# A change to a kernel

A Trainium2 kernel in Tile. Each change is traced through the code before it is run; then its result is given, and at the end why.

## The inputs

From the reference program:

~~~python
D_MODEL = 1024
BATCH = 1
SEQ = 1024
DEPTH = 1
SB_HEADS = 8
SB_HEAD_DIM = 64
SB_WIDTH = SB_HEADS * SB_HEAD_DIM
Q_BLOCK = 128
DN_HEADS = 4
DN_HEAD_DIM = 128
DN_WIDTH = DN_HEADS * DN_HEAD_DIM
CONV_K = 4
CHUNK = 64
N_EXPERTS = 16
N_GROUPS = 4
EXPERTS_PER_GROUP = N_EXPERTS // N_GROUPS
TOP_K = 2
D_EXPERT = 512
ROUTE_BLOCK = 128
DEEPNORM_ALPHA = (2 * DEPTH) ** 0.25
DEEPNORM_BETA = (8 * DEPTH) ** -0.25
LN_EPS = 1e-5
NORM_EPS = 1e-6
PROJ_SPLITS = (SB_WIDTH, SB_WIDTH, SB_WIDTH, DN_WIDTH, DN_WIDTH, DN_WIDTH, DN_WIDTH, DN_HEADS, DN_HEADS, D_MODEL, D_MODEL)
VALUE_COLS = (2, 5)
PROJ_WIDTH = sum(PROJ_SPLITS)
kernel_name = "stickbreak_gdn_gated_hybrid_moe"
_drawn_inputs = setup_inputs
def setup_inputs(seed: int = 0) -> dict:
    key = jax.random.key(seed)
    ks = jax.random.split(key, 20)
    f32 = jnp.float32
    L, D, E, F = DEPTH, D_MODEL, N_EXPERTS, D_EXPERT
    nrm = lambda k, shape: jax.random.normal(k, shape, f32)
    x = nrm(ks[0], (BATCH, SEQ, D))
    col_scale = jnp.concatenate([jnp.full((wd,), DEEPNORM_BETA if i in VALUE_COLS else 1.0, f32) for i, wd in enumerate(PROJ_SPLITS)])
    w_in = nrm(ks[1], (L, D, PROJ_WIDTH)) * (D ** -0.5) * col_scale
    conv_w = nrm(ks[2], (L, CONV_K, 3 * DN_WIDTH)) * (CONV_K ** -0.5)
    a_log = jnp.log(jax.random.uniform(ks[3], (L, DN_HEADS), f32, 1.0, 16.0))
    dt = jnp.exp(jax.random.uniform(ks[4], (L, DN_HEADS), f32, math.log(1e-3), math.log(1e-1)))
    dt_bias = dt + jnp.log(-jnp.expm1(-dt))
    onorm_g = 1.0 + 0.02 * nrm(ks[5], (L, DN_HEAD_DIM))
    w_br_a = nrm(ks[6], (L, SB_WIDTH, D)) * (SB_WIDTH ** -0.5) * DEEPNORM_BETA
    w_br_b = nrm(ks[7], (L, DN_WIDTH, D)) * (DN_WIDTH ** -0.5) * DEEPNORM_BETA
    w_o = nrm(ks[8], (L, D, D)) * (D ** -0.5) * DEEPNORM_BETA
    ln1_g = 1.0 + 0.02 * nrm(ks[9], (L, D))
    ln1_b = 0.01 * nrm(ks[10], (L, D))
    w_router = nrm(ks[11], (D, E)) * (D ** -0.5)
    router_bias = 0.01 * nrm(ks[12], (E,))
    w_gate = nrm(ks[13], (L, E, D, F)) * (D ** -0.5) * DEEPNORM_BETA
    w_up = nrm(ks[14], (L, E, D, F)) * (D ** -0.5) * DEEPNORM_BETA
    w_down = nrm(ks[15], (L, E, F, D)) * (F ** -0.5) * DEEPNORM_BETA
    ln2_g = 1.0 + 0.02 * nrm(ks[16], (L, D))
    ln2_b = 0.01 * nrm(ks[17], (L, D))
    return {"x": x, "w_in": w_in, "conv_w": conv_w, "a_log": a_log, "dt_bias": dt_bias, "onorm_g": onorm_g, "w_br_a": w_br_a, "w_br_b": w_br_b, "w_o": w_o, "ln1_g": ln1_g, "ln1_b": ln1_b, "w_router": w_router, "router_bias": router_bias, "w_gate": w_gate, "w_up": w_up, "w_down": w_down, "ln2_g": ln2_g, "ln2_b": ln2_b}
def setup_inputs(seed=0):
    import zlib
    import numpy as np
    out = dict(_drawn_inputs(seed))
    spreads = {}
    factors = {'onorm_g': 28.582, 'ln1_b': 4.713, 'router_bias': 3.047, 'ln2_g': 8.167, 'ln2_b': 16.442}
    for name, (base, spread) in spreads.items():
        noise = np.random.default_rng([zlib.crc32(name.encode()), seed]).standard_normal(out[name].shape)
        drawn = base * np.exp(spread * noise) if base else spread * noise
        out[name] = __import__('jax').numpy.asarray(drawn.astype(out[name].dtype))
    for name, factor in factors.items():
        out[name] = (out[name] * factor).astype(out[name].dtype)
    return out
~~~

## The kernel

This version passes the check below. Parts that the changes do not touch are left out, as marked.

~~~python
import math
from contextlib import ExitStack
import concourse.bass as bass
import concourse.tile as tile
from concourse import mybir
import concourse._compat as _compat
def _warn_once_fixed(msg, *args, **kwargs):
    kwargs.pop("level", None)
_compat.warn_once_per_call_stack = _warn_once_fixed
_compat.log.warn_once_per_call_stack = _warn_once_fixed
try:
    bass.log.warn_once_per_call_stack = _warn_once_fixed
except Exception:
    pass
FT = mybir.dt.float32
FR = mybir.dt.float32r
BF = mybir.dt.bfloat16
I32 = mybir.dt.int32
AF = mybir.ActivationFunctionType
OP = mybir.AluOpType
AX = mybir.AxisListType
P = 128
D = 1024
S = 1024
NB = S // P
KT = D // P
# ... lines 27 to 29 left out
NE = 16
FE = 512
# ... lines 32 to 40 left out
    for _, c in ap.ap[1:]:
# ... lines 42 to 71 left out
        for lst, wr in ((ins, False), (outs, True)):
# ... lines 73 to 77 left out
class Engine:
    def __init__(self, clk, name, real):
        self.clk, self.name, self.real = clk, name, real
    def __getattr__(self, op):
        fn = getattr(self.real, op)
        def call(*args, **kw):
            aps = [a for a in args if isinstance(a, bass.AP)]
            outs = [kw[k] for k in ("out", "accum_out") if isinstance(kw.get(k), bass.AP)]
            ins = [a for k, a in kw.items() if isinstance(a, bass.AP) and k not in ("out", "accum_out")]
# ... lines 87 to 95 left out
            if "dma" in op:
                cost = 128.0 * n * 4 / 330.0 + 150.0
                lat = LATI if kw.get("compute_op") is not None else LATD
                if eng == "G":
                    self.clk.eng["G"] = self.clk.eng.get("G", 0.0) + 1000.0
                eng = "D"
            elif eng == "T":
# ... lines 103 to 105 left out
                elif dt == FR:
                    cost = 0.427 * max(_free(o), 252)
                elif dt == FT:
# ... lines 109 to 111 left out
            elif eng == "V":
                fast = op in ("tensor_scalar", "tensor_copy", "memset")
                cost = 65.0 + n * (0.53 if fast else 1.05) * KV
            elif eng == "A":
# ... lines 116 to 127 left out
KA = 1.218
KP = 288.192
LATX = 83.495
LATD = 1873.998
LATI = 8000.0
NEW = 15
NER = 8
NM = 43
NL = 2
SPARE = 3
# ... lines 138 to 148 stand in the diff
DOWN = ((0, 0), (0, 1), (1, 0), (1, 1), (2, 0), (3, 0), (2, 1), (3, 1))
FILLS = (2, 1, 0, 2, 1, 0, 1, 0, 0, 1, 0, 1, 1, 1, 0, 1)
EARLY = 3
FIRSTF = (0, 0, 0, 2, 1, 0, 1, 1, 0, 1, 2, 1, 0, 1, 1, 1)
LA = 10
LB = 10
LC = 6
HOLD = 4
NH = 6
RES = 2
RESF = 3
def build(ctx, tc, x, w_in, conv_w, a_log, dt_bias, onorm_g, w_br_a, w_br_b, w_o, ln1_g, ln1_b,
          w_router, router_bias, w_gate, w_up, w_down, ln2_g, ln2_b, out, dbg=None, stop=None):
    nc = tc.nc
    clk = Clock()
    V, A, G, T, Q = (Engine(clk, n, e) for n, e in (("V", nc.vector), ("A", nc.scalar), ("G", nc.gpsimd),
                                                    ("T", nc.tensor), ("Q", nc.sync)))
    dbg = dbg or {}
    kp = ctx.enter_context(tc.tile_pool(name="consts", bufs=1))
    dp = ctx.enter_context(tc.tile_pool(name="dram", bufs=1, space=bass.MemoryType.DRAM))
    mp = ctx.enter_context(tc.tile_pool(name="slots", bufs=1, reuse_waits="tile"))
    few = ctx.enter_context(tc.tile_pool(name="few", bufs=3, reuse_waits="tile"))
    first = ExitStack()
    tp = first.enter_context(tc.tile_pool(name="small", bufs=3))
    pst = ExitStack()
    pool = {"ps": pst.enter_context(tc.tile_pool(name="psum", bufs=8, space=bass.MemoryType.PSUM))}
    class Slots:
        def __init__(self, pool, tag, width, count):
            self.width, self.open, self.base = width, [], {}
            self.add(pool, tag, count)
        def add(self, pool, tag, count):
            for i in range(count):
                place = [pool, f"{tag}{i}", None]
                self.open.append(place)
                self.get([P, self.width], place=place)
                place[2] = self.base.popitem()[1][1]
                self.open.append(place)
        def get(self, shape, dt=FT, name=None, place=None):
            place = place or min(self.open, key=lambda a: clk.ready(_span(a[2]), False))
            self.open.remove(place)
            pool, tag, _ = place
            t = pool.tile([P, self.width], dt, name=tag, tag=tag)
            _SAME[t.tensor.name] = tag
            v = t[:shape[0], :math.prod(shape[1:])]
            if len(shape) > 2:
                d = "abcd"[:len(shape) - 1]
                v = v.rearrange(f"p ({' '.join(d)}) -> p {' '.join(d)}", **dict(zip(d, shape[1:])))
            place[2] = t
            self.base[id(v)] = (place, v)
            return v
        def free(self, *views):
            for v in views:
                self.open.append(self.base.pop(id(v))[0])
    m4 = Slots(mp, "m", 1024, NM)
    m2 = Slots(mp, "h", 512, NH)
    new, drop = m4.get, m4.free
    def ps(shape, dt=FT, name="p", tag="ps"):
        return pool[tag].tile(shape, dt, name=name, tag=tag)
    def view(ap, off, dims):
        return bass.AP(tensor=ap.tensor, offset=ap.offset + off, ap=dims)
    def copy(o, i, scale=1.0):
        A.activation(o, i, AF.Copy, scale=scale)
    def lo_part(lo, src, hi):
        V.tensor_tensor(lo, src, hi.bitcast(FT), op=OP.subtract)
    def rsqrt_(o, src, n, mul, eps, post=None):
        t = tp.tile([P, n], FT, name="rs", tag="rs")
        V.tensor_scalar(t, src, mul, eps, op0=OP.mult, op1=OP.add)
# ... lines 216 to 218 left out
    def once(shape, dt=FT, name="c"):
        return tp.tile(list(shape), dt, name=name, tag=name, bufs=1)
    jp = new([P, P], I32, "jp")
    G.iota(jp, pattern=[[1, P]], base=0, channel_multiplier=-1)
    ident = kp.tile([P, P], FT, name="ident")
    V.tensor_scalar(ident, jp, 0.0, None, op0=OP.is_equal)
    uinc = once([P, P], name="uinc")
    V.tensor_scalar(uinc, jp, 0.0, None, op0=OP.is_ge)
    lstr = once([P, P], name="lstr")
    V.tensor_scalar(lstr, jp, 0.0, None, op0=OP.is_lt)
    ustr_b = kp.tile([P, P], BF, name="ustr_b")
    V.tensor_scalar(ustr_b, jp, 0.0, None, op0=OP.is_gt)
# ... lines 231 to 237 left out
    G.iota(pidx, pattern=[[0, 1]], base=0, channel_multiplier=1)
    cidx = new([P, P], I32, "cidx")
    G.iota(cidx, pattern=[[1, P]], base=0, channel_multiplier=0)
    lvl = []
    pbi = once([P, 4], I32, "pbi")
    pb = once([P, 4], name="pb")
# ... lines 244 to 255 left out
        V.tensor_tensor(m, m, uinc, op=OP.mult)
# ... lines 257 to 286 left out
    def need(k, halves=0):
        def short():
            j = busy[0]
            first_ = j is head[0] or urgent and not j[2]
            spare = 0 if first_ else RES if j[2] else RESF
# ... lines 292 to 296 left out
    def run_jobs(jobs, width, fillers=()):
        jobs = list(jobs)
        active = []
        fill = list(fillers)
# ... lines 301 to 345 left out
        def get(self, c0):
            if all(k != c0 for k, _ in self.ready):
                spare, self.spare = self.spare, 0
                for group in (self.order, self.raw):
                    for i, k in enumerate(group):
                        if (k if group is self.order else k[0]) == c0:
                            group.insert(0, group.pop(i))
                if all(k != c0 for k, _ in self.raw):
                    self.load()
                    self.raw.insert(0, self.raw.pop())
                self.split()
                self.spare = spare
            i = next(i for i, (k, _) in enumerate(self.ready) if k == c0)
            return self.ready.pop(i)[1]
# ... lines 360 to 375 left out
        T.matmul(pt, lh, rh, start=first, stop=False)
        T.matmul(pt, lh, rl, start=False, stop=False)
        T.matmul(pt, ll, rh, start=False, stop=last)
# ... lines 379 to 382 left out
        for half in range(2):
# ... lines 384 to 402 left out
    pt = ps([P, 48], name="pcw")
# ... lines 404 to 413 left out
    beta, g, egc, egd, last, negc = (sm(n) for n in ("beta", "g", "egc", "egd", "last", "negc"))
# ... lines 415 to 418 left out
        pt = ps([P, NB, 8], name="pba")
# ... lines 420 to 428 left out
        V.tensor_scalar(t1, t1, 1.0, None, op0=OP.add)
# ... lines 430 to 433 left out
        V.tensor_tensor(t1, t1, xa, op=OP.min)
        A.activation(t1, t1, AF.Exp)
        V.tensor_scalar(t2, t1, 2.0, None, op0=OP.add)
        V.reciprocal(t2, t2)
        V.tensor_tensor(t1, t1, t2, op=OP.mult)
        V.tensor_tensor(t2, t1, t1, op=OP.mult)
# ... lines 440 to 443 left out
        V.scalar_tensor_tensor(t3, t3, 2.0, t1, op0=OP.mult, op1=OP.mult)
        V.tensor_scalar(xa, xa, 0.0, None, op0=OP.max)
        V.tensor_tensor(t3, t3, xa, op=OP.add)
# ... lines 447 to 450 left out
        pt = ps([P, 3, HB * NB], name="pgc")
# ... lines 452 to 482 left out
        pt = ps([P, 4, P], name="pn")
# ... lines 484 to 492 left out
        for half in range(2):
# ... lines 494 to 508 left out
    def job_gdn(h):
# ... lines 510 to 529 left out
        for half in range(2):
            back(half, 0, kn)
            yield 0
        for half in range(2):
# ... lines 534 to 536 left out
        for half in range(2):
# ... lines 538 to 546 left out
        for half in range(2):
# ... lines 548 to 612 left out
        for li, m in enumerate(lvl):
            yield from need(1, 2)
            lt = new([P, NB, P], FT, "lt")
            V.tensor_tensor(lt, at, m[:, None, :].to_broadcast([P, NB, P]), op=OP.mult)
            yield R(X, lt)
            ys = []
            for half in range(2):
                py = ps([P, 4, P], name="py")
# ... lines 621 to 696 left out
        while h not in spilled:
# ... lines 698 to 707 left out
        for half in range(2):
# ... lines 709 to 769 left out
    def job_att(p):
# ... lines 771 to 774 left out
        def use_k(sl, pt):
            for i in range(2):
                src = pt[64 * i:64 * i + 64]
# ... lines 778 to 781 left out
        def use_q(sl, pt):
            for i in range(2):
                src = pt[64 * i:64 * i + 64]
# ... lines 785 to 792 left out
        units = [(i2, hd) for i2 in range(4) for hd in range(2)]
        am = {}
        def stage_a(u):
            i2, hd = u
            for tb in (2 * i2, 2 * i2 + 1):
# ... lines 798 to 810 left out
                G.affine_select(kt[:, n - P:n], kt[:, n - P:n], pattern=[[-1, P]], compare_op=OP.is_gt,
                                fill=1.0, base=0, channel_multiplier=1)
                G.affine_select(bt[:, n - P:n], bt[:, n - P:n], pattern=[[-1, P]], compare_op=OP.is_gt,
                                fill=0.0, base=0, channel_multiplier=1)
# ... lines 815 to 819 left out
        def stage_b(u):
# ... lines 821 to 829 left out
            def av(hi, lo, jp):
                vt = vst[hh, jp][:, :, hl, :]
                for part in (hi, lo):
                    for sb in range(2):
                        lst_ = jp == i2 and part is lo and sb == 1
                        if jp == i2 and sb == 1:
                            T.matmul(po[:, P:], vt[:, sb, :], part[:, 256:384], start=False, stop=lst_)
                        else:
                            T.matmul(po, vt[:, sb, :], part[:, 256 * sb:256 * sb + 256],
                                     start=(jp == 0 and part is hi and sb == 0), stop=lst_)
            for jp in range(i2 + 1):
                pt = ps([P, 512], name="paT")
                for sb in range(2):
                    s0 = (2 * jp + sb) * P
                    for tt in range(2):
# ... lines 845 to 850 left out
                        T.transpose(pt[:, o0:o0 + P], a[tt][:, s0:s0 + P], ident)
                w = 384 if jp == i2 else 512
                yield from need(0, 2)
                hi = m2.get([P, 512], FR, "ahi")
                lo = m2.get([P, 512], FR, "alo")
                copy(hi[:, :w], pt[:, :w])
                lo_part(lo[:, :w], pt[:, :w], hi[:, :w])
                yield 0
                if pend is not None:
                    yield R(pend[1])
                    av(*pend)
                    m2.free(*pend[:2])
# ... lines 863 to 867 left out
            m2.free(*pend[:2])
            t = tp.tile([P, 2 * P], FT, name="osum", tag="osum", bufs=2)
            r = slice(64 * hd, 64 * hd + 64)
            copy(t[r], po[64:])
            V.tensor_tensor(oa[r, 256 * i2:256 * i2 + 256], po[:64], t[r], op=OP.add)
            yield 0
        yield from stage_a(units[0])
        for i, u in enumerate(units):
            if i + 1 < len(units):
                yield from stage_a(units[i + 1])
# ... lines 878 to 880 left out
        drop(oa, *kh, *kl, *qs)
        if p % 2:
            drop(*(vst.pop((p // 2, b2)) for b2 in range(NB // 2)))
        if "oa" in dbg:
            Q.dma_start(dbg["oa"][p], oa)
    make = {"d": lambda i: job_decay(), "g": job_gdn, "v": job_v, "a": job_att}
    jobs = [make[j[0]](int(j[1])) for j in JOBS.split()]
    left = run_jobs(jobs, WIDTH, [[job_fill(), 0.0, False]])
    if stop == "att":
        return
# ... lines 891 to 897 stand in the diff
    rb, cw1, bw1 = (rc[:, i] for i in range(3))
    io16 = kp.tile([P, NE], FT, name="io16")
    ebase = kp.tile([1, NE], BF, name="ebase")
    pair = kp.tile([P, NB, 2, 2], FT, name="pair")
    ohs = kp.tile([P, NB + 1, NE], BF, name="ohs")
    cnt = kp.tile([1, NE], I32, name="cnt")
    gs8 = kp.tile([P, 2, 8], FT, name="gs8")
    oh0, slot0 = [], []
    tok2 = kp.tile([P, NB, 2], BF, name="tok2")
    ix0 = kp.tile([P, 2], I32, name="ix0")
    lnp = kp.tile([P, 2, KT], FT, name="lnp")
    def route_consts():
        Q.dma_start(wr, w_router.rearrange("(k p) e -> p k e", p=P))
        Q.dma_start(rb, view(router_bias, 0, [[0, P], [1, NE]]))
        for i, src in enumerate((ln1_g, ln1_b)):
            Q.dma_start(lnp[:, i, :], view(src, 0, [[1, P], [P, KT]]))
        G.iota(io16, pattern=[[1, NE]], base=0, channel_multiplier=0, allow_small_or_imprecise_dtypes=True)
        G.iota(ebase, pattern=[[S, NE]], base=0, channel_multiplier=0, allow_small_or_imprecise_dtypes=True)
        for j in range(2):
            G.iota(pair[:, :, j, 0], pattern=[[P, NB]], base=-S * j, channel_multiplier=1,
                   allow_small_or_imprecise_dtypes=True)
        oh0.append(m4.get([P, 1024]))
        oh0.append(oh0[0].bitcast(BF).rearrange("p (t s) -> p t s", t=NB))
        slot0.append(m2.get([P, 512]))
        G.iota(slot0[0][:, :2 * P], pattern=[[1, 2 * P]], base=-2 * S, channel_multiplier=0, allow_small_or_imprecise_dtypes=True)
        for t in range(NB):
            V.memset(tok2[:, t, 0:1], float(P * t - S))
        G.iota(tok2[:, :, 1], pattern=[[0, NB]], base=0, channel_multiplier=1, allow_small_or_imprecise_dtypes=True)
        V.memset(ohs[:, 0, :], 0.0)
        V.memset(gs8, -BIG)
        z = new([P, D], FT, "zero")
# ... lines 929 to 936 stand in the diff
            V.memset(li, 0.0)
            if j == 0:
                V.memset(li[:, :, 0], float(S))
            Q.dma_start(lst[j].rearrange("(p s) c -> p (s c)", p=P), li.rearrange("p s c -> p (s c)"))
            drop(li)
        wk = new([P, KT + 2, NE])
        t, cs = wk[:, :KT], wk[:, KT:]
        for dst, i in ((t, 1), (wr, 0)):
            V.tensor_tensor(dst, wr, lnp[:, i, :, None].to_broadcast([P, KT, NE]), op=OP.mult)
        for i, src in enumerate((wr, t)):
            V.tensor_reduce(cs[:, i], src.rearrange("p k e -> p e k"), axis=AX.X, op=OP.add)
        csum.append(wk)
    csum = []
    def route_sums():
        wk = csum.pop()
        pt = ps([P, 2, NE], name="pcs")
# ... lines 953 to 955 left out
    mg_d = dp.tile([KT, P, S], FT, name="mg_d")
# ... lines 957 to 969 left out
    def load_wo(k):
        raw = new([P, D], FT, "woraw")
# ... lines 972 to 978 left out
    def load_m(tb, k0=0, k1=KT):
        if tb not in mt:
            mt[tb] = new([P, KT, P]), new([P, KT, P], FR), new([P, KT, P], FR)
        Q.dma_start(mt[tb][0][:, k0:k1, :], view(mg_d, tb * P + k0 * P * S, [[S, P], [P * S, k1 - k0], [1, P]]))
    def split_m(tb, k0=0, k1=KT):
        raw, h, l = (t[:, k0:k1, :] for t in mt[tb])
        copy(h, raw)
# ... lines 986 to 988 left out
    def merge(d, sg):
# ... lines 990 to 994 left out
        for i in (1, 0):
            for half in range(2):
                sl = slice(512 * half, 512 * half + 512)
# ... lines 998 to 1028 left out
    def wo_half(tb, half, ks=range(KT)):
# ... lines 1030 to 1033 left out
    class Post:
# ... lines 1035 to 1038 left out
        def start(self):
            self.hx = m4.get([P, D])
            self.hT = m4.get([P, KT, P])
            self.sw = tp.tile([P, 8], FT, name="lnw", tag="lnw")
# ... lines 1043 to 1049 left out
        def stats(self):
            sw = self.sw
# ... lines 1052 to 1055 left out
        def turn(self, half, eng=None):
# ... lines 1057 to 1068 left out
        def choose(self):
            tb, w, sc, sw, rs, pl = self.tb, self.w, self.sc, self.sw, self.rs, self.pl
# ... lines 1071 to 1091 left out
            m1, m2, m3 = (w[:, 8, 4 * i:4 * i + 4] for i in range(3))
# ... lines 1093 to 1103 left out
            ix = tp.tile([P, 8], mybir.dt.uint32, name="ix", tag="ix")
# ... lines 1105 to 1125 left out
        def rank(self):
# ... lines 1127 to 1136 left out
            for j in range(2):
                V.scalar_tensor_tensor(jk, oh2[:, j], 1.0, ex, op0=OP.mult, op1=OP.mult,
                                       accum_out=sc[:, 24 + j:25 + j])
# ... lines 1140 to 1156 left out
            for j in range(2):
                V.scalar_tensor_tensor(jk, oh2[:, j], 1.0, pp_, op0=OP.mult, op1=OP.mult,
                                       accum_out=sc[:, 26 + j:27 + j])
# ... lines 1160 to 1195 left out
    while left and filling:
        next(left[0][0])
    ctx.enter_context(tc.manual_schedule())
    def late_fill(i, c0, acts):
        pair_ = w_fill.get(c0)
        h, l = (t.rearrange("p (k c) -> p k c", k=KT) for t in pair_)
        for half in range(2):
            sl = slice(half * 512, half * 512 + 512)
            pt = ps([P, 512], name="pj")
# ... lines 1205 to 1210 left out
            for _ in range(min(2, len(acts))):
                acts.pop(0)()
            t = m2.get([P, 512])
            copy(t, pt)
            A.dma_start(spill[i][:, sl], t)
            m2.free(t)
# ... lines 1217 to 1220 left out
    def act_split_o(i):
        oh[i], ol[i] = split_slot(oraw.pop(i))
    seq = (4, 5, 6, 7, 0, 1, 2, 3)
    acts = [w_mrg.load, lambda: first_g.extend(load_g(0)), w_mrg.load]
    for j, i in enumerate(seq):
        acts.append(lambda i=i: act_load_o(i))
# ... lines 1227 to 1231 left out
    acts += [lambda: [A.activation(t, t, AF.Sigmoid) for t in first_g], route_consts]
    for n, c0 in enumerate([c for c, _ in w_fill.ready + w_fill.raw] + w_fill.order):
# ... lines 1234 to 1236 left out
    tp = few
    late_pool = ctx.enter_context(tc.tile_pool(name="late", bufs=1, reuse_waits="tile"))
    m4.add(late_pool, "l", NL)
# ... lines 1240 to 1247 left out
    if stop == "merge":
        return
    for tb in range(2):
        load_m(tb, 7)
    for tb in range(2):
        split_m(tb, 7)
    for ks in (range(0, 7), (7,)):
        for tb in range(2):
            for half in range(2):
                wo_half(tb, half, ks)
# ... lines 1258 to 1268 stand in the diff
            if i < 8:
                fh, gu, kh = i // 4, (i // 2) % 2, i % 2
                q.dma_start(raw.rearrange("p (k c) -> p k c", k=4),
                            view(w_up if gu else w_gate, (e * D + 4 * kh * P) * FE + 256 * fh,
                                 [[FE, P], [P * FE, 4], [1, 256]]))
            else:
# ... lines 1275 to 1281 stand in the diff
            ehigh.append((k, h))
            epos[1] += 1
    def e_low():
        if ehigh:
            k, h = ehigh.pop(0)
            raw = eraw.pop(k)
            l = m4.get([P, 1024], FR)
            lo_part(l, raw, h)
            m4.free(raw)
# ... lines 1291 to 1296 stand in the diff
        e_ahead()
    g1 = bcast_row(ln1_g)
    b1 = bcast_row(ln1_b)
    def turns(*gens):
        gens = list(gens)
        while gens:
            for g in list(gens):
                if next(g, gens) is gens:
                    gens.remove(g)
                else:
                    yield
    def steps(gen, n=None):
        while n is None or n > 0:
            if next(gen, gen) is gen:
# ... lines 1311 to 1317 left out
    for tb in range(2):
        po[tb].start()
        for half in range(2):
# ... lines 1321 to 1323 left out
    for tb in range(2):
# ... lines 1325 to 1327 left out
    for tb in range(2, NB):
        cur, prev, late = po[tb], po[tb - 1], tb == NB - 1
        cur.start()
# ... lines 1331 to 1333 left out
        else:
            e_ahead()
        wo_half(tb, 0, range(3))
        if late:
# ... lines 1338 to 1343 left out
        cur.resid(0)
        if tb + 1 < NB:
            split_m(tb + 1)
        while normed:
            normed.pop(0).store(Q if late else A)
        if late:
# ... lines 1350 to 1392 left out
    xgs = [m4.get([P, D]) for _ in range(3)]
    for t in xgs:
        G.memset(t, 0.0)
    def gather(ix, t, src=None):
        G.indirect_dma_start(out=t, out_offset=None, in_=h_d if src is None else src,
                             in_offset=bass.IndirectOffsetOnAxis(ap=ix, axis=0),
                             bounds_check=S - 1, oob_is_err=False)
    e_ahead(12)
# ... lines 1401 to 1406 left out
    pz = [ps([P, 512], name="pz") for half in range(2)]
    for half in range(2):
        T.matmul(pz[half], ident, b1[:, 512 * half:512 * half + 512], start=True, stop=False)
    z.norm(0)
    dg = m2.get([P, P])
    copy(dg, ident, z.rs)
    ch = z.choose()
    for _ in range(4):
        next(ch)
    for half in range(2):
        sl = slice(512 * half, 512 * half + 512)
        T.matmul(pz[half], dg, z.hx[:, sl], start=False, stop=True)
        copy(z.hx[:, sl], pz[half])
    m2.free(dg)
    z.store(Q)
    while epos[1] < HIGHS:
# ... lines 1423 to 1425 left out
    m4.free(g1, b1, oh0[0])
    m2.free(slot0[0])
# ... lines 1428 to 1430 left out
    for t in ("pa", "pb"):
        pool[t] = ctx.enter_context(tc.tile_pool(name="psum_" + t, bufs=4, space=bass.MemoryType.PSUM))
    l2v = [m4.get([P, 1024]) for j in range(2)]
    l2 = [t[:NE, :6 * P].rearrange("e (s c) -> e s c", c=2) for t in l2v]
    for j in range(2):
        Q.dma_start(l2[j].rearrange("e s c -> e (s c)"), view(lst[j], 0, [[2 * S, NE], [1, 6 * P]]))
    both1 = late_pool.tile([P, KT, 3 * P // 2], FR, name="both1")
    xs = [[m4.get([P, KT, P], FR) for _ in range(2)], [both1[:, :, P // 2:], m4.get([P, KT, P], FR)]]
    def x_prep(blk, half, tag, t=None):
        h, l = (x_[:, 4 * half:4 * half + 4, :] for x_ in xs[blk])
        pt = ps([P, 4, P], name="pxe", tag=tag)
        for i in range(4):
            k = 4 * half + i
            T.transpose(pt[:, i, :], (xgs[blk] if t is None else t)[:, k * P:(k + 1) * P], ident)
        copy(h, pt)
# ... lines 1446 to 1451 stand in the diff
        hid, th, tl = m2.get([P, FE]), m2.get([P, 4, P], FR), m2.get([P, 4, P], FR)
        pu, py, used = {}, [], []
        def up(fh, i, half):
            if not i and not half:
                pu[fh] = ps([P, 2, 256], name="pgu", tag=tag)
            for k in range(4 * half, 4 * half + 4):
                wh, wl = (t[:, 256 * (k % 4):256 * (k % 4) + 256] for t in ew[e, 4 * fh + 2 * i + half])
                mm3(pu[fh][:, i, :], xh_[:, k, :], xl_[:, k, :], wh, wl, k == 0, k == KT - 1)
            if last:
                used.append((e, 4 * fh + 2 * i + half))
        def silu(fh):
            A.activation(hid[:, 256 * fh:256 * fh + 256], pu[fh][:, 0, :], AF.Silu)
        def gate(fh):
            sl = slice(256 * fh, 256 * fh + 256)
            V.tensor_tensor(hid[:, sl], hid[:, sl], pu[fh][:, 1, :], op=OP.mult)
        def tr(fh):
            pt = ps([P, 2, P], name="phd", tag=tag)
            for i in range(2):
                f = 2 * fh + i
                T.transpose(pt[:, i, :], hid[:, f * P:(f + 1) * P], ident)
            sl = slice(2 * fh, 2 * fh + 2)
            copy(th[:, sl, :], pt)
            lo_part(tl[:, sl, :], pt, th[:, sl, :])
        def down(f, half):
            if not f:
                py.append(ps([P, 512], name="pdn", tag=tag))
            sl = slice(512 * half, 512 * half + 512)
            wh, wl = ew[e, 8 + f]
            mm3(py[half], th[:, f, :], tl[:, f, :], wh[:, sl], wl[:, sl], f == 0, f == 3)
            if last and half:
                used.append((e, 8 + f))
        steps = [lambda j=j: up(j // 4, j // 2 % 2, j % 2) for j in range(8)]
# ... lines 1484 to 1492 stand in the diff
                yield
            for g in after.get(j, []):
                g()
            if j == pause:
                yield
            if j >= pause:
                while used:
                    m4.free(*ew.pop(used.pop(0)))
# ... lines 1501 to 1551 stand in the diff
        R = P // 2
        hid, ho = m2.get([R, FE]), m2.get([P, 4, 2, R], FR)
        pu, py = {}, []
        def twice(pt, st, wh, wl, first, last):
            T.matmul(pt, st, wh, start=first, stop=False)
            T.matmul(pt, st, wl, start=False, stop=last)
        def up(fh, i, half):
            if not half:
                pu[fh, i] = ps([P, 256], name="pgu", tag=tag)
            for k in range(4 * half, 4 * half + 4):
                wh, wl = (t[:, 256 * (k % 4):256 * (k % 4) + 256] for t in ew[e, 4 * fh + 2 * i + half])
                twice(pu[fh, i], both1[:, k, :P], wh, wl, k == 0, k == KT - 1)
        def both_parts(fh, i):
            sl = slice(256 * fh, 256 * fh + 256)
            t = m2.get([R, 256])
            copy(t, pu[fh, i][R:])
            V.tensor_tensor(t, t, pu[fh, i][:R], op=OP.add)
            if i == 0:
                A.activation(hid[:, sl], t, AF.Silu)
                V.tensor_scalar(hid[:, sl], hid[:, sl], wslot, None, op0=OP.mult)
            else:
                V.tensor_tensor(hid[:, sl], hid[:, sl], t, op=OP.mult)
            m2.free(t)
        def tr(fh):
            pt = ps([P, 2, R], name="phd", tag=tag)
            for i in range(2):
                f = 2 * fh + i
                T.transpose(pt[:, i, :], hid[:, f * P:(f + 1) * P], ident[:R, :R])
            sl = slice(2 * fh, 2 * fh + 2)
            copy(ho[:, sl, 0], pt)
            lo_part(ho[:, sl, 1], pt, ho[:, sl, 0])
        def down(f, half):
            if not f:
                py.append(ps([P, 512], name="pdn", tag=tag))
            sl = slice(512 * half, 512 * half + 512)
            wh, wl = ew[e, 8 + f]
            twice(py[half], ho[:, f].rearrange("p a b -> p (a b)"), wh[:, sl], wl[:, sl], f == 0, f == 3)
        for j in range(8):
            up(j // 4, j // 2 % 2, j % 2)
            if j % 2:
                both_parts(j // 4, j // 2 % 2)
            if j == 5:
                tr(0)
        for j, (f, half) in enumerate(DOWN):
            down(f, half)
            if j == 3:
                tr(1)
        ys = xgs[2]
        for half in range(2):
            t, sl = m2.get([R, 512]), slice(512 * half, 512 * half + 512)
            copy(t, py[half][R:])
            V.tensor_tensor(ys[:R, sl], t, py[half][:R], op=OP.add)
            m2.free(t)
        m2.free(hid, ho)
# ... lines 1606 to 1612 stand in the diff
    pt = []
    def lists():
        V.tensor_tensor(l2[0], l2[0], l2[1], op=OP.add)
        pt.append(ps([P, 2, 3, NE], name="pl2", tag="pb"))
        for j in range(2):
            for i in range(3):
                T.transpose(pt[0][:, j, i, :], l2[0][:, i * P:(i + 1) * P, j], ident[:NE, :NE])
        m4.free(*l2v)
    def listed():
        V.tensor_copy(idx, pt[0][:, 0])
        copy(wsl, pt[0][:, 1])
    start = {"H": e_high, "L": e_low, "U": lambda: next(begun), "R": lambda: e_ahead(NER, A), "S": lists, "I": listed}
    start.update({c: lambda n=n: x_prep(n // 2, n % 2, "pa" if n < 2 else "pb") for n, c in enumerate("ABCD")})
    counts = []
    def skip_hint(c, least, label):
        tc.mark_branch_hint_location(label, hint=c > least, engines=[mybir.EngineType.PE])
    def count0():
        counts.append(nc.values_load(cnt[:, 0:1], min_val=0, max_val=S))
        skip_hint(counts[0], P, "more0")
    start["N"] = count0
    for c in START:
        start[c]()
    for tb in range(NB - 2, NB):
        po[tb].keep()
    for tb in range(NB - 2, NB):
# ... lines 1638 to 1644 stand in the diff
            tb = len(ts)
            ts.append(m4.get([P, D]))
            Q.dma_start(ts[tb], acc_d[tb * P:(tb + 1) * P, :])
    def place(i):
        G.indirect_dma_start(out=out[0], out_offset=bass.IndirectOffsetOnAxis(ap=idx[:, 0, NE - 2 + i:NE - 1 + i], axis=0),
                             in_=lt[i], in_offset=None, bounds_check=S - 1, oob_is_err=False)
    def norm_rows():
# ... lines 1652 to 1671 stand in the diff
                yield
            for early in ((True, False) if n <= NB + 1 else (False, True)):
                if one and early:
                    t, sw = one
                    rsqrt_(sw[:, 4:5], sw[:, 3:4], 1, 1.0 / D, LN_EPS)
                    V.scalar_tensor_tensor(t, t, sw[:, 2:3], g2b2[0], op0=OP.add, op1=OP.mult)
                    yield
                if two and not early:
                    t, sw = two
                    V.scalar_tensor_tensor(t, t, sw[:, 4:5], g2b2[1], op0=OP.mult, op1=OP.add)
# ... lines 1682 to 1705 stand in the diff
                half_block(e, idx[:P // 2, 1, col], wsl[:P // 2, 1, col], "pb")
            with tc.If(c > 3 * P // 2, label=f"whole{e}"):
                skip_hint(c, 2 * P, f"twice{e}")
                gather(idx[:, 2, col], xgs[2])
                expert_block(e, 1, idx[:, 1, col], wsl[:, 1, col], "pb")
                with tc.If(c > 2 * P, label=f"twice{e}"):
                    skip_hint(c, 3 * P, f"many{e}")
                    for half in range(2):
                        x_prep(1, half, "pb", xgs[2])
# ... lines 1715 to 1743 stand in the diff
        'w_router', 'router_bias', 'w_gate', 'w_up', 'w_down', 'ln2_g', 'ln2_b']
def kernel(**inputs):
    import numpy as np
    import concourse.bacc as bacc
    from concourse.bass_utils import run_bass_kernel_spmd
    nc = bacc.Bacc("TRN2", target_bir_lowering=False, num_devices=1)
    arrays, args = {}, []
    for name in _INS:
        a = np.ascontiguousarray(inputs[name])
        arrays[f"in_{name}_dram"] = a
        args.append(nc.dram_tensor(f"in_{name}_dram", a.shape, mybir.dt.from_np(a.dtype),
                                   kind="ExternalInput").ap())
    args.append(nc.dram_tensor("out_0_dram", (1, S, D), FT, kind="ExternalOutput").ap())
# ... lines 1757 to 1761 left out
~~~

## The check

Each version is built for the chip and then run in the instruction-level simulator with its race detector on. The run must end, and the outputs must be finite and agree with the reference within bounds. A version can fail by a data race, a semaphore race, a deadlock, NaN or inf, wrong values, a read of memory that it has not written, or a refusal by the build. The simulator fills memory that was never written with NaN and refuses most reads of bytes that still belong to an earlier tile. Tile gives a tile its slot at its first write; tiles of one tag take their slots in the order in which the code first writes them, while other ready work may be reordered; a deadlock over slots is found when the kernel is built.

## Change 1, to the kernel above

~~~diff
--- before.py
+++ after.py
@@ -138,11 +138,11 @@
 LEAD = 1
 XAT = 6
 VLAT = 113.241
-LATE = 8
 HIGHS = 8
 START = 'LLLLABHUHNLUHLUHLLUSRCLIDLLUL'
-LASTF = (1, 2, 1, 0, 2, 0, 1, 0, 1, 1, 1, 1, 1, 0, 0, 0)
-TAIL = (1, 2, 1, 2, 2, 1, 2, 1, 2, 1, 1, 1, 1, 1, 1, 1)
+TAIL = ((0,) * 12 + (1, 1, 1, 1), (2, 2, 2, 2, 2, 2, 1, 2, 1, 1, 1, 1, 1, 1, 1, 1))
+PAUSE = 3
+FETCH = 5
 TR0 = 5
 TR = 2
 TURN = (2, 3, 4, 5)
@@ -891,7 +891,6 @@
     lst = [dp.tile([NE * S, 2], FT, name=f"lst{j}") for j in range(2)]
     h_d = dp.tile([S + JUNK, D], FT, name="h_d")
     acc_d = dp.tile([S + JUNK, D], FT, name="acc_d")
-    add_d = dp.tile([S, D], FT, name="add_d")
     BIG = 1.0e30
     wr = kp.tile([P, KT, NE], FT, name="wr_")
     rc = kp.tile([P, 3, NE], FT, name="rc")
@@ -929,8 +928,6 @@
         V.memset(z, 0.0)
         Q.dma_start(h_d[S:, :], z)
         Q.dma_start(acc_d[S:, :], z)
-        for tb in range(NB):
-            Q.dma_start(add_d[tb * P:(tb + 1) * P, :], z)
         drop(z)
         for j in range(2):
             li = new([P, P, 2], FT, "linit")
@@ -1258,11 +1255,12 @@
     ew = {}
     eraw = {}
     todo = [(e, i) for e in range(NE) for i in range(12)]
+    parted = 12 * (NE - 1)
     epos = [0, 0]
     ehigh = []
     held = []
-    def e_ahead(limit=NER, q=Q):
-        while epos[0] < len(todo) and epos[0] - epos[1] < limit and len(m4.open) > SPARE:
+    def e_ahead(limit=NER, q=Q, spare=SPARE):
+        while epos[0] < len(todo) and epos[0] - epos[1] < limit and len(m4.open) > spare:
             e, i = todo[epos[0]]
             epos[0] += 1
             raw = m4.get([P, 1024])
@@ -1275,7 +1273,7 @@
                 q.dma_start(raw, w_down[0, e, (i - 8) * P:(i - 7) * P, :])
             eraw[e, i] = raw
     def e_high():
-        if epos[1] < len(todo):
+        if epos[1] < parted:
             k = todo[epos[1]]
             h = m4.get([P, 1024], FR)
             copy(h, eraw[k])
@@ -1291,6 +1289,11 @@
             ew[k] = (h, l)
             while held and held[0][0] <= epos[1]:
                 m4.free(held.pop(0)[1])
+    def e_plain():
+        while epos[0] < len(todo):
+            e_ahead(12, spare=0)
+        for i in range(12):
+            ew[NE - 1, i] = (eraw.pop((NE - 1, i)),)
     def e_split():
         e_high()
         e_low()
@@ -1446,6 +1449,12 @@
         lo_part(l, pt, h)
         if blk and t is None:
             G.tensor_copy(both1[:, 4 * half:4 * half + 4, :P // 2], l[:, :, :P // 2])
+    def plain_prep(x_, t, half, tag):
+        pt = ps([P, 4, P], name="pxe", tag=tag)
+        for i in range(4):
+            k = 4 * half + i
+            T.transpose(pt[:, i, :], t[:, k * P:(k + 1) * P], ident)
+        copy(x_[:, 4 * half:4 * half + 4, :], pt)
     def expert_steps(e, blk, ix, wslot, tag, fill=None, pause=-1):
         xh_, xl_ = xs[blk]
         last = fill is not None
@@ -1484,9 +1493,12 @@
         steps += [lambda f=f, half=half: down(f, half) for f, half in DOWN]
         after = {3: [lambda: silu(0), lambda: gate(0)], TR0: [lambda: tr(0)], 7: [lambda: silu(1), lambda: gate(1)],
                  8 + TR: [lambda: tr(1)]}
-        if last and e + 1 < NE:
+        if last and e + 1 < NE - 1:
             for n, j in enumerate(TURN):
                 after.setdefault(8 + j, []).append(lambda n=n: x_prep(1 - n // 2, n % 2, tag))
+        elif last:
+            for n, j in enumerate(TURN[:2]):
+                after.setdefault(8 + j, []).append(lambda n=n: plain_prep(x15[0], xgs[0], n, tag))
         for j, f in enumerate(steps):
             f()
             if j <= pause:
@@ -1501,51 +1513,63 @@
             if last:
                 for _ in range(fills(e)[j]):
                     fill()
-            if last and e == NE - 2 and j == LATE:
-                lt.append(m4.get([P, D]))
-                gather(ix, lt[0], acc_d)
-                g2b2.extend(m4.get([P, D]) for _ in range(2))
-                for t, src in zip(g2b2, (ln2_g, ln2_b)):
-                    Q.dma_start(t, view(src, 0, [[0, P], [1, D]]))
-            if last and e == NE - 1:
-                if j == LATE:
-                    lt.extend(m4.get([P, D]) for _ in range(2))
-                    gather(ix, lt[1], acc_d)
-                    gather(ix, lt[2], add_d)
-                if j == LATE + 4:
-                    V.tensor_tensor(lt[1], lt[1], lt[2], op=OP.add)
-                    m4.free(lt[2])
+            if last and e == NE - 2:
+                if j == 2:
+                    g2b2.extend(m4.get([P, D]) for _ in range(2))
+                    for t, src in zip(g2b2, (ln2_g, ln2_b)):
+                        Q.dma_start(t, view(src, 0, [[0, P], [1, D]]))
                 if j == 7:
                     m4.free(*xs[0])
-                more_rows()
-                for _ in range(TAIL[j]):
+                if j > pause:
+                    more_rows()
+                for _ in range(TAIL[0][j]):
                     next(tail, None)
         m2.free(hid, th, tl)
-        def with_sums(t, sums):
-            for half in range(2):
-                sl = slice(512 * half, 512 * half + 512)
-                V.scalar_tensor_tensor(t[:, sl], py[half], wslot, t[:, sl], op0=OP.mult, op1=OP.add,
-                                       accum_out=sums[:, half:half + 1])
-        if last and e == NE - 1:
-            with_sums(lt[1], lw[1])
-            return
-        if last and e == NE - 2:
-            def rest():
-                ys = m4.get([P, D])
-                for half in range(2):
-                    A.activation(ys[:, 512 * half:512 * half + 512], py[half], AF.Copy, scale=wslot)
-                with_sums(lt[0], lw[0])
-                G.indirect_dma_start(out=add_d, out_offset=bass.IndirectOffsetOnAxis(ap=ix, axis=0),
-                                     in_=ys, in_offset=None, bounds_check=S - 1, oob_is_err=False)
-                m4.free(ys)
-            after_more.append(rest)
-            return
         ys = m4.get([P, D])
         for half in range(2):
             A.activation(ys[:, 512 * half:512 * half + 512], py[half], AF.Copy, scale=wslot)
         G.indirect_dma_start(out=acc_d, out_offset=bass.IndirectOffsetOnAxis(ap=ix, axis=0),
                              in_=ys, in_offset=None, compute_op=OP.add, bounds_check=S - 1, oob_is_err=False)
-        held.append((epos[1] + HOLD, ys))
+        if e < NE - 2:
+            held.append((epos[1] + HOLD, ys))
+        else:
+            m4.free(ys)
+    def plain_steps(e, x_, ix, wslot, tag, py):
+        hid, th = m2.get([P, FE]), m2.get([P, 4, P])
+        pu = {}
+        def up(fh, i, half):
+            if not i and not half:
+                pu[fh] = ps([P, 2, 256], name="pgu", tag=tag)
+            for k in range(4 * half, 4 * half + 4):
+                w = ew[e, 4 * fh + 2 * i + half][0][:, 256 * (k % 4):256 * (k % 4) + 256]
+                T.matmul(pu[fh][:, i, :], x_[:, k, :], w, start=k == 0, stop=k == KT - 1)
+        def gated(fh):
+            sl = slice(256 * fh, 256 * fh + 256)
+            A.activation(hid[:, sl], pu[fh][:, 0, :], AF.Silu)
+            V.tensor_tensor(hid[:, sl], hid[:, sl], pu[fh][:, 1, :], op=OP.mult)
+        def tr(fh):
+            pt = ps([P, 2, P], name="phd", tag=tag)
+            for i in range(2):
+                f = 2 * fh + i
+                T.transpose(pt[:, i, :], hid[:, f * P:(f + 1) * P], ident)
+            copy(th[:, 2 * fh:2 * fh + 2, :], pt)
+        def down(f, half):
+            if not f:
+                py.append(ps([P, 512], name="pdn", tag=tag))
+            T.matmul(py[half], th[:, f, :], ew[e, 8 + f][0][:, 512 * half:512 * half + 512], start=f == 0, stop=f == 3)
+        for j in range(8):
+            up(j // 4, j // 2 % 2, j % 2)
+            if j % 4 == 3:
+                gated(j // 4)
+            if j == TR0:
+                tr(0)
+            yield j
+        for j, (f, half) in enumerate(DOWN):
+            down(f, half)
+            if j == TR:
+                tr(1)
+            yield 8 + j
+        m2.free(hid, th)
     def expert_block(*args):
         steps(expert_steps(*args))
     def half_block(e, ix, wslot, tag):
@@ -1606,7 +1630,7 @@
         G.indirect_dma_start(out=acc_d, out_offset=bass.IndirectOffsetOnAxis(ap=ix, axis=0),
                              in_=ys[:R], in_offset=None, compute_op=OP.add, bounds_check=S - 1, oob_is_err=False)
     def fills(e):
-        return FIRSTF if e == 0 else LASTF if e == NE - 2 else FILLS
+        return FIRSTF if e == 0 else (0,) * 16 if e == NE - 2 else FILLS
     idx = kp.tile([P, 3, NE], I32, name="idx")
     wsl = kp.tile([P, 3, NE], FT, name="wsl")
     begun = expert_steps(0, 0, idx[:, 0, 0:1], wsl[:, 0, 0:1], "pa", e_split, EARLY)
@@ -1638,7 +1662,7 @@
         po[tb].kept()
     for blk in range(2):
         gather(idx[:, blk, 1:2], xgs[blk])
-    ts, lt, g2b2, after_more = [], [], [], []
+    ts, lt, g2b2, x15, summed = [], [], [], [], []
     lw = [kp.tile([P, 8], FT, name=f"lsw{i}") for i in range(2)]
     def more_rows():
         while len(ts) < NB and len(m4.open) > 4:
@@ -1652,20 +1676,21 @@
         while len(m4.open) < 2:
             yield
         junk, sws = m4.get([P, D]), m2.get([P, NB, 8])
-        units = [None] + list(range(NB)) + [None]
+        units = list(range(NB)) + [None, None]
         one = two = None
         for n in range(NB + 4):
             cur = None
             if n < NB + 2:
                 tb = units[n]
-                if tb is None:
-                    i = int(n > 0)
-                    t, sw = cur = lt[i], lw[i]
+                if n == NB + 1:
+                    while not summed:
+                        yield
+                    t, sw = cur = lt[1], lw[1]
                     V.tensor_scalar(sw[:, 2:3], sw[:, 0:1], sw[:, 1:2], -1.0 / D, op0=OP.add, op1=OP.mult)
                 else:
-                    while len(ts) <= tb:
+                    while len(ts if n < NB else lt) <= (tb or 0):
                         yield
-                    t, sw = cur = ts[tb], sws[:, tb, :]
+                    t, sw = cur = (ts[tb], sws[:, tb, :]) if n < NB else (lt[0], lw[0])
                     A.activation(junk, t, AF.Copy, accum_out=sw[:, 0:1])
                     V.tensor_scalar(sw[:, 2:3], sw[:, 0:1], -1.0 / D, None, op0=OP.mult)
                 A.activation(junk, t, AF.Square, bias=sw[:, 2:3], accum_out=sw[:, 3:4])
@@ -1682,24 +1707,48 @@
                     tb = units[n - 2]
                     if tb is not None:
                         Q.dma_start(out[0, tb * P:(tb + 1) * P, :], t)
-                    if tb == NB - 1:
-                        place(0)
-                    if tb is None and n > 2:
-                        place(1)
+                    else:
+                        place(n - 2 - NB)
             one, two = cur, one
             yield
         m4.free(junk)
     tail = norm_rows()
-    for e in range(NE):
+    def other_rows():
+        c, e = counts[NE - 1], NE - 1
+        x_ = xgs[1].rearrange("p (k r) -> p k r", k=KT)
+        with tc.If(c > P, label=f"more{e}"):
+            with tc.For_i(1, (c + (P - 1)) // P, 1) as b:
+                li, w = listed_rows(e, b)
+                gather(li, xgs[2])
+                for half in range(2):
+                    plain_prep(x_, xgs[2], half, "pb")
+                py = []
+                for _ in plain_steps(e, x_, li, w, "pb", py):
+                    pass
+                for half in range(2):
+                    A.activation(xgs[2][:, 512 * half:512 * half + 512], py[half], AF.Copy, scale=w)
+                G.indirect_dma_start(out=acc_d, out_offset=bass.IndirectOffsetOnAxis(ap=li, axis=0),
+                                     in_=xgs[2], in_offset=None, compute_op=OP.add, bounds_check=S - 1, oob_is_err=False)
+    def listed_rows(e, b):
+        lp = [tp.tile([P, 2], FT, name=f"lp{j}", tag=f"lp{j}", bufs=1) for j in range(2)]
+        for j in range(2):
+            Q.dma_start(lp[j], lst[j][bass.ds(e * S + b * P, P), :])
+        V.tensor_tensor(lp[0], lp[0], lp[1], op=OP.add)
+        li = tp.tile([P, 1], I32, name="li", tag="li", bufs=1)
+        V.tensor_copy(li, lp[0][:, 0:1])
+        return li, lp[0][:, 1:2]
+    for e in range(NE - 1):
         col = slice(e, e + 1)
         if e + 1 < NE:
             counts.append(nc.values_load(cnt[:, e + 1:e + 2], min_val=0, max_val=S))
         c = counts[e]
         def fill():
-            if e + 1 < NE:
-                e_split()
-        for _ in range(12 - sum(fills(e))):
-            fill()
+            e_split()
+        if e < NE - 2:
+            for _ in range(12 - sum(fills(e))):
+                fill()
+        while e == NE - 2 and held:
+            m4.free(held.pop(0)[1])
         with tc.If(c > P, label=f"more{e}"):
             skip_hint(c, 3 * P // 2, f"whole{e}")
             with tc.If(c < 3 * P // 2 + 1, label=f"half{e}"):
@@ -1715,29 +1764,42 @@
                     expert_block(e, 1, idx[:, 2, col], wsl[:, 2, col], "pb")
                     with tc.If(c > 3 * P, label=f"many{e}"):
                         with tc.For_i(3, (c + (P - 1)) // P, 1) as b:
-                            lp = [tp.tile([P, 2], FT, name=f"lp{j}", tag=f"lp{j}", bufs=1) for j in range(2)]
-                            for j in range(2):
-                                Q.dma_start(lp[j], lst[j][bass.ds(e * S + b * P, P), :])
-                            V.tensor_tensor(lp[0], lp[0], lp[1], op=OP.add)
-                            li = tp.tile([P, 1], I32, name="li", tag="li", bufs=1)
-                            V.tensor_copy(li, lp[0][:, 0:1])
+                            li, w = listed_rows(e, b)
                             gather(li, xgs[2])
                             for half in range(2):
                                 x_prep(1, half, "pb", xgs[2])
-                            expert_block(e, 1, li, lp[0][:, 1:2], "pb")
-        if e == NE - 1:
-            m4.free(*xgs, xs[1][1])
-            more_rows()
-            for f in after_more:
-                f()
+                            expert_block(e, 1, li, w, "pb")
+        late = e == NE - 2
         if e:
-            begun = expert_steps(e, 0, idx[:, 0, col], wsl[:, 0, col], "pa", fill)
-        if e + 1 < NE:
-            skip_hint(counts[e + 1], P, f"more{e + 1}")
+            begun = expert_steps(e, 0, idx[:, 0, col], wsl[:, 0, col], "pa", fill, PAUSE if late else -1)
+        skip_hint(counts[e + 1], P, f"more{e + 1}")
+        if late:
+            m4.free(xs[1][1])
+            x15.append(m4.get([P, KT, P]))
+            for _ in range(PAUSE + 2):
+                next(begun)
+            other_rows()
+            m4.free(xgs[1], xgs[2])
         steps(begun)
         if e + 2 < NE:
-            for blk in range(2):
+            for blk in range(1 if e + 2 == NE - 1 else 2):
                 gather(idx[:, blk, e + 2:e + 3], xgs[blk])
+        if e + 2 == NE - 1:
+            e_plain()
+    m4.free(xgs[0])
+    col, py = slice(NE - 1, NE), []
+    for j in plain_steps(NE - 1, x15[0], idx[:, 0, col], wsl[:, 0, col], "pa", py):
+        if j == FETCH:
+            lt.extend(m4.get([P, D]) for _ in range(2))
+            for i, t in enumerate(lt):
+                gather(idx[:, 0, NE - 2 + i:NE - 1 + i], t, acc_d)
+        for _ in range(TAIL[1][j]):
+            next(tail, None)
+    for half in range(2):
+        sl = slice(512 * half, 512 * half + 512)
+        V.scalar_tensor_tensor(lt[1][:, sl], py[half], wsl[:, 0, col], lt[1][:, sl], op0=OP.mult, op1=OP.add,
+                               accum_out=lw[1][:, half:half + 1])
+    summed.append(True)
     for _ in tail:
         pass
 _INS = ['x', 'w_in', 'conv_w', 'a_log', 'dt_bias', 'onorm_g', 'w_br_a', 'w_br_b', 'w_o', 'ln1_g', 'ln1_b',
~~~

### Trace

1. The hunks, in the diff's order.
- Constants: `LATE` and `LASTF` go. `TAIL` becomes two rows, and `PAUSE = 3` and `FETCH = 5` arrive.
- `add_d` and its eight zeroing DMAs go.
- `parted = 180`, `e_ahead(..., spare)`, the `e_high` limit, and `e_plain`. These touch the `m4` slots, `eraw` and `ew`.
- `plain_prep`: PSUM `pxe`, written as fp32.
- `expert_steps`: for e=14, `plain_prep` into `x15`, a new `g2b2` place, `more_rows`, and a scatter on every path.
- `plain_steps`: fp32 expert. It uses two `m2` slots and pgu/phd/pdn banks.
- `fills(14)` is all zero.
- `norm_rows`: units reordered, and a wait on `summed`.
- `other_rows` and `listed_rows`: a runtime loop over blocks of expert 15.
- Main loop to e=14, then expert 15 outside it.

2. Split accounting. `while epos[1] < HIGHS` gives 8, and `START` has four H, so 12. Its twelve L match these. Experts 0 to 13 add 12 each: `sum(FILLS)` = 2+1+0+2+1+0+1+0+0+1+0+1+1+1+0+1 = 12, and others are topped up by `12 - sum(fills(e))`. After e=13 `epos[1]` = 180 = `parted`, so expert 15 is never split. `eraw` then holds only (15, i) keys, and `eraw.pop((NE - 1, i))` finds each one.

3. Can `while epos[0] < len(todo)` in `e_plain` spin for ever? It needs `epos[0] - 180 < 12` and an open slot. Slots are 43 + 2 = 45. Held after e=13: `xgs` 3, `xs[0]` 2, `xs[1][1]` 1, expert 14 pairs 24, and one `ys` (its threshold is 184). That is 31. Twelve raw tiles give 43, so 2 are open. Any permanent `m4` holder in the omitted lines would have to number above two to break this. The printed lines free `g1`, `b1`, `oh0[0]` and `l2v`; whether `Post.kept` frees its tiles is left out. On the printed lines the loop ends.

4. Entry to e=14. `while e == NE - 2 and held` frees the `ys`: 3 open. The `expert_block` calls inside the If take one and free it, by `m4.free(ys)`. Then `m4.free(xs[1][1])` makes 4, and `x15` makes 3. Is `xs[1]` needed later? Besides the calls from `START`, emitted before the loop, `x_prep` runs only where `e + 1 < NE - 1` or inside the If of e≤14, which is already emitted. It closes.

5. The pause. With `pause=3` the generator yields after `f()` at j=0,1,2,3 and again after the after-list at j=3: five yields, and `PAUSE + 2` = 5. `silu(0)` and `gate(0)` are therefore issued, and `pu[0]` is complete before the branch. At j=2 `g2b2` takes two slots: 1 open. No `m4.get` occurs in `other_rows`. For `m2`, expert 14 holds 3 and `plain_steps` takes 2, so 5 of 6. `th`, `tl` and `x15` are first written after the branch, but their places are out of `open`, so no inner tile shares their tags.

6. `other_rows`. For c=1024 the loop runs b=1 to 7, and the last slice is 15*1024+896 to 16384, exactly `NE * S`. Padding rows carry index S and weight 0. The gather skips them, and `xgs[2]` keeps finite older data. `x_` is a view of `xgs[1]`, whose expert-14 rows were transposed during e=13, and the 15-gather uses only `range(1)`. `plain_prep` fills k=0..7 before the matmuls. `xgs[2]` is read by the transposes, then rewritten from `py`, then scattered. Tile orders each reuse, the loop included. `listed_rows` reads `tp`, which is `few` by then. At c≤128 nothing is needed, because block 0 comes later.

7. Banks. In `plain_steps` each pgu bank holds groups i=0 and i=1. Does the second `start` clear the first's bits? By the Trainium skill's page on PSUM it does, over the whole bank, but i=0 gets its last matmul at j=1 (`k == KT - 1`) before i=1 starts at j=2. Nothing accumulates into i=0 afterwards, and the data stays. The pdn halves have separate banks. In "pa", two pdn banks stay open, leaving two for phd and the two pxe tiles. The earlier form ran four pxe there. GpSimd touches no PSUM in the new code, and `V.scalar_tensor_tensor` takes one PSUM tensor and one SBUF tensor, which is legal.

8. Operands. `ew[15, i]` is a one-tuple, indexed with `[0]`. The weight, `x_` and `th` are all FT, with widths 256 and 512 within a bank. The fp32 `ident` matmul on `b1` at width 512 is the same kind. `tr(0)` at j=5 follows `gated(0)` at j=3. `tr(1)` at down step 2 precedes f=2 at step 4. `x15` is written at steps 10 and 11 of e=14 from `xgs[0]`, gathered after e=13. Its readers come after the loop.

9. Rows of the result. After `other_rows`, `m4.free(xgs[1], xgs[2])` gives 3 open. At j=3 `used` frees four pairs: 11. At j=4 one pair more gives 13, and `more_rows` takes 8 and leaves 5, so all `ts` are issued there. Are these rows complete? They include experts 0 to 13, the later blocks of 14 and the later blocks of 15. They lack block 0 of 14 and block 0 of 15. Those rows are replaced by `place(0)` and `place(1)`.

10. `lt` is gathered at j=5 of expert 15, after the e=14 scatter into `acc_d`, a tracked read after write. A token in both block-0 lists has a stale `lt[0]` row without expert 15, but `lt[1]` holds 14's part plus its own `py`, and `place(1)` is issued after `place(0)` onto the same `out[0]`. The final value is right. Rows with index S are left as the slot was. This hazard is not new in kind: the removed lines gathered into fresh `m4` tiles with the same indices, and such rows are dropped by `bounds_check=S - 1`.

11. `norm_rows` by hand. n=0..7 use `ts`. n=8 waits on `lt`, and n=9 waits on `summed`. At n=9 `one` is `lt[0]`, which gets its `rsqrt_`. At n=10 `two` is `lt[0]`, `units[8]` is None, and the call is `place(0)`. Then `one` is `lt[1]`. At n=11 the call is `place(1)`. At n=9, `two` is `ts[7]` and its store precedes both. `lw[1]` columns 0 and 1 come from the two `accum_out` before `summed.append(True)`, so the generator cannot read them early. `g2b2` is loaded at j=2 of e=14, before the first `next(tail, None)` at j=12.

12. `m4.free(*xs[0])` at j=7 follows the last `up`. `counts[15]` is loaded at the start of e=14, ahead of the hint and `other_rows`. `add_d` and `LATE` have no reader left in the printed text.

13. Weighing. No printed line gives a fault. The riskiest new access is the early `ts` read of `acc_d`, before block 0 of experts 14 and 15 is added. It is closed by `place(n - 2 - NB)` after the last row store, with the `lt` gather after the e=14 scatter. The remaining doubt is the two-slot margin in `e_plain` and the skipped rows of `lt`. The forecast is that the version passes.

Verdict before the run: it passes the check (chance of passing: 80 in 100).

### Result

The version passed the check. It also gave the right result on a Trainium2 chip.

## Why change 1 passed

A near version read memory that it had not written, or went out of bounds:

~~~text
RuntimeError: Attempt to read data for sbuf tensor lsw1_9836 (id: 1256) accessed memory that's uninitialized
~~~

From that version to this one:

~~~diff
--- before.py
+++ after.py
@@ -1663,5 +1663,5 @@
     for blk in range(2):
         gather(idx[:, blk, 1:2], xgs[blk])
-    ts, lt, g2b2, x15 = [], [], [], []
+    ts, lt, g2b2, x15, summed = [], [], [], [], []
     lw = [kp.tile([P, 8], FT, name=f"lsw{i}") for i in range(2)]
     def more_rows():
@@ -1684,4 +1684,6 @@
                 tb = units[n]
                 if n == NB + 1:
+                    while not summed:
+                        yield
                     t, sw = cur = lt[1], lw[1]
                     V.tensor_scalar(sw[:, 2:3], sw[:, 0:1], sw[:, 1:2], -1.0 / D, op0=OP.add, op1=OP.mult)
@@ -1798,4 +1800,5 @@
         V.scalar_tensor_tensor(lt[1][:, sl], py[half], wsl[:, 0, col], lt[1][:, sl], op0=OP.mult, op1=OP.add,
                                accum_out=lw[1][:, half:half + 1])
+    summed.append(True)
     for _ in tail:
         pass
~~~

The deciding risk is the order in which the Python code emits the tail. `norm_rows` is a generator driven by `next(tail, None)` between the steps of `plain_steps`, while the sums in `lw[1]` are written only after that loop, by `V.scalar_tensor_tensor(... accum_out=lw[1][:, half:half + 1])`. Tile orders conflicting accesses in the order they are traced. It cannot make a read wait for a write that is emitted later.

`TAIL[0]` gives 4 advances and `TAIL[1]` gives 23, so 27 advances come before the writes. At `n == NB + 1` the generator emits `V.tensor_scalar(sw[:, 2:3], sw[:, 0:1], sw[:, 1:2], ...)` on `lw[1]`. `while not summed: yield` holds it there until `summed.append(True)`, which follows both halves. The final `for _ in tail` then drains the rest.

The near version lacks only this list, wait and append. Its message names `lsw1_9836`, the tile of `lw[1]`, as uninitialized, so the read was emitted ahead of the `accum_out` writes. The message names the tensor but not the instruction; that first `tensor_scalar` is the likely reader. The rule comes from the code's trace order and the message.

The early `ts` reads miss block 0 of experts 14 and 15, and the two `place` calls, emitted after the row stores, replace those rows.

The trace in hindsight. Step 11 decided it: it puts the `summed` wait at n=9 and states that the generator cannot read `lw[1]` columns 0 and 1 early. Step 13 ranks the early `ts` read of `acc_d` as riskiest instead; the near run shows the unguarded `lw[1]` read was a real break.

The pass settles the doubt of steps 3 and 13 about the two open slots in `e_plain`, which rested on left-out lines of `Post`, since the build ended. It also settles, for these inputs, the rows of `lt` that the gather skips in step 10. The runtime blocks of `other_rows` in step 6 were emitted and built; whether these inputs entered that loop is not shown.

To carry over. When a Python generator emits reads between other steps, check that the writes of each tile it reads are emitted earlier. If they are emitted after the driving loop, look for an explicit flag that the generator waits on, as here for `lw[1]`.
